# A change to a kernel

A Trainium2 kernel in raw Bass. Each change is traced through the code before it is run; then its result is given, and at the end why.

## The inputs

From the reference program:

~~~python
D_MODEL = 1024
BATCH = 1
SEQ = 512
DEPTH = 2
DEC_BATCH = 8
DEC_SEQ = 8
PAST_LEN = 2048
PAGE_SIZE = 128
N_A_LAYERS = DEPTH // 2
N_B_LAYERS = DEPTH - N_A_LAYERS
A_EXPAND = 128
A_HEADS = D_MODEL // A_EXPAND
A_DK = A_EXPAND
A_DV = D_MODEL // A_HEADS
A_CHUNK = 64
B_HEADS = 16
B_HEAD_DIM = D_MODEL // B_HEADS
Q_BLOCK = 128
D_FF = ((8 * D_MODEL // 3 + 255) // 256) * 256
RMS_EPS = 1e-6
MASK_VALUE = -1e30
MIN_F = 1e-30
kernel_name = 'hgrn2_fox_yoco_step'
F32 = jnp.float32
_drawn_inputs = setup_inputs
def setup_inputs(seed: int = 0) -> dict:
    key = jax.random.key(seed)
    ks = jax.random.split(key, 24)
    n_pages = PAST_LEN // PAGE_SIZE
    n_used = DEC_BATCH * n_pages
    n_pool = (5 * n_used + 3) // 4
    res = (2 * DEPTH) ** -0.5
    sd = D_MODEL ** -0.5
    def nrm(k, shape, s):
        return s * jax.random.normal(k, shape, F32)
    def gain(k, shape):
        return 1.0 + 0.05 * jax.random.normal(k, shape, F32)
    page_table = jax.random.permutation(ks[6], n_pool)[:n_used].reshape(DEC_BATCH, n_pages).astype(jnp.int32)
    return {
        'x_prompt': nrm(ks[0], (BATCH, SEQ, D_MODEL), 1.0),
        'x_sample': nrm(ks[1], (DEC_BATCH, DEC_SEQ, D_MODEL), 1.0),
        'state_hgrn': nrm(ks[2], (N_A_LAYERS, DEC_BATCH, A_HEADS, A_DK, A_DV), 0.5),
        'cache_k': nrm(ks[3], (n_pool, PAGE_SIZE, B_HEADS, B_HEAD_DIM), 1.0),
        'cache_v': nrm(ks[4], (n_pool, PAGE_SIZE, B_HEADS, B_HEAD_DIM), 1.0),
        'cache_logf': jax.nn.log_sigmoid(3.0 + jax.random.normal(ks[5], (n_pool, PAGE_SIZE, B_HEADS), F32)),
        'page_table': page_table,
        'a_norm': gain(ks[7], (N_A_LAYERS, D_MODEL)),
        'a_w_in': nrm(ks[8], (N_A_LAYERS, D_MODEL, 2 * A_HEADS * A_DK + 2 * A_HEADS * A_DV), sd),
        'a_lb': nrm(ks[9], (N_A_LAYERS, A_HEADS * A_DK), 0.5),
        'a_onorm': gain(ks[10], (N_A_LAYERS, A_DV)),
        'a_w_out': nrm(ks[11], (N_A_LAYERS, A_HEADS * A_DV, D_MODEL), sd * res),
        'kv_norm': gain(ks[12], (D_MODEL,)),
        'w_kvf': nrm(ks[13], (D_MODEL, 2 * B_HEADS * B_HEAD_DIM + B_HEADS), sd),
        'b_f': 3.0 + nrm(ks[14], (B_HEADS,), 0.1),
        'k_norm': gain(ks[15], (B_HEAD_DIM,)),
        'b_norm': gain(ks[16], (N_B_LAYERS, D_MODEL)),
        'b_wq': nrm(ks[17], (N_B_LAYERS, D_MODEL, B_HEADS * B_HEAD_DIM), sd),
        'q_norm': gain(ks[18], (N_B_LAYERS, B_HEAD_DIM)),
        'b_wo': nrm(ks[19], (N_B_LAYERS, B_HEADS * B_HEAD_DIM, D_MODEL), sd * res),
        'ffn_norm': gain(ks[20], (DEPTH, D_MODEL)),
        'w_gate_up': nrm(ks[21], (DEPTH, D_MODEL, 2 * D_FF), sd),
        'w_down': nrm(ks[22], (DEPTH, D_FF, D_MODEL), (D_FF ** -0.5) * res),
    }
def setup_inputs(seed=0):
    import zlib
    import numpy as np
    out = dict(_drawn_inputs(seed))
    spreads = {}
    factors = {'cache_logf': 2.934, 'a_onorm': 3.198, 'b_norm': 8.0, 'q_norm': 8.0}
    for name, (base, spread) in spreads.items():
        noise = np.random.default_rng([zlib.crc32(name.encode()), seed]).standard_normal(out[name].shape)
        drawn = base * np.exp(spread * noise) if base else spread * noise
        out[name] = __import__('jax').numpy.asarray(drawn.astype(out[name].dtype))
    for name, factor in factors.items():
        out[name] = (out[name] * factor).astype(out[name].dtype)
    return out
~~~

## The kernel

This version passes the check below. Parts that the changes do not touch are left out, as marked.

~~~python
from contextlib import ExitStack
import numpy as np
import concourse.bass as bass
from concourse import mybir
F32 = mybir.dt.float32
F32R = mybir.dt.float32r
I32 = mybir.dt.int32
ACT = mybir.ActivationFunctionType
ALU = mybir.AluOpType
AX = mybir.AxisListType
P = 128
D = 1024
# ... lines 13 to 1466 left out
                    key(n, 3)
                if n % 2 == 0 and 2 <= n <= KSTEPS:
                    group_max(n // 2 - 1)
                    if n % SEQ_STEPS == 0:
                        maximum(n // SEQ_STEPS - 1)
                if turned is not None and n < KSTEPS:
                    unit_copy(2 * turned + 1)
                for c in range(NB):
                    for half in range(2):
                        if n == prob_step(c, half):
                            probability(c, 2 * half + 1)
                    if n == prob_step(c, 1):
                        new_probabilities(c)
                        sums(c)
                for c in range(NB):
                    if n == out_step(c):
                        finish(c)
                if turned is not None and n >= KSTEPS:
                    unit_copy(2 * turned + 1)
                if t is not None:
                    unit_max(2 * t)
                    unit_max(2 * t + 1)
                if n < KSTEPS and n % SEQ_STEPS == TAIL_AT:
                    tail(n // SEQ_STEPS)
                if t is not None:
                    unit_scale(2 * t)
                    unit_scale(2 * t + 1)
                if n == 0:
                    queries(1)
                if n % SEQ_STEPS == 2 and 2 <= n // SEQ_STEPS + 1 < NB:
                    queries(n // SEQ_STEPS + 1)
            raw, high, low = (r[:, KD:2 * KD, :] for r in k.ring)
            dve.wait_ge(nextw["high"], 2)
            dve.tensor_tensor(low, raw, high.bitcast(F32), ALU.subtract).then_inc(nextw["second"], 1)
class Split:
    def __init__(self, k, oT, high, low):
        self.k, self.o, self.high, self.low = k, oT[:].rearrange("p (k n) -> p k n", n=T), high, low
        self.rounded, self.rest = k.sem("sr_high"), k.sem("sr_low")
    def scalar(self, act):
        for f in range(KD):
            act.activation(self.high[:, f, :], self.o[:, f, :], ACT.Copy).then_inc(self.rounded, 1)
    def vector(self, dve):
        for f in range(KD):
            dve.wait_ge(self.rounded, f + 1)
            dve.tensor_tensor(self.low[:, f, :], self.o[:, f, :], self.high[:, f, :].bitcast(F32), ALU.subtract).then_inc(self.rest, 1)
A22, A11, S1, S3, A12, S2, S4 = range(7)
def fast_products():
    return ((A11, 0, 0), (S1, 1, 2), (S2, 4, 0), (A12, 2, 1), (S3, 5, 0), (S4, 3, 2), (A22, 6, 0))
def trunk(k, name, gains, layer, w_first, split=None, heads=None, ready=0, begun=0, small=None, spilled=False):
    nc, ps, gain = k.nc, k.ps, gains[f"ffn{layer}"]
    e = {n: k.sem(f"{name}_{n}") for n in (
        "weighed", "high", "low", "used", "freed", "streamed", "squared", "added", "summed", "logged", "rstd", "xhigh", "xlow",
        "gated", "silu", "scaled", "product", "parthigh", "partlow", "poollow", "multiplied", "taken", "snapped", "gained", "crossed",
        "combhigh", "comblow")}
    loaded = [k.sem(f"{name}_loaded{s}") for s in range(2)]
    fetched, later = ([k.sem(f"{name}_{n}{s}") for s in range(2)] for n in ("fetched", "later"))
    sums = {x: [k.sem(f"{name}_sum{x}_{s}") for s in range(2)] for x in (S1, S2, S4)}
    restored = [k.sem(f"{name}_restored{f}") for f in range(KD)] if spilled else []
    chunks = [(0, 4), (4, 10), (10, 16), (16, KF)]
    C = len(chunks)
    ROWS = KD // 2
    UNITS = [("o", f) for f in range(KD)]
    for c, (first, end) in enumerate(chunks):
        UNITS += [("g", i) for i in range(first + (1 if c else 0), end)]
        if c < C - 1:
            UNITS += [("g", end)]
        UNITS += [("d", c, j) for j in range(ROWS)]
    TAIL = len(UNITS)
    if heads:
        UNITS += [("f", 0)] + [(g, j) for g in "qkv" for j in range(KD)]
    N = len(UNITS)
    sources = {"o": (w_first, 0), "f": (k.w["w_kvf"], 2 * D), "q": (k.w["b_wq"][0], 0), "k": (k.w["w_kvf"], 0), "v": (k.w["w_kvf"], D)}
    sh, sl = k.fh[:, 0:KD, :], k.fh[:, KD:2 * KD, :]
    def kind(n):
        return UNITS[n][0] if 0 <= n < N else ""
    def width(n):
        return BH if kind(n) == "f" else P
    def plain(n):
        return n if n < KD else KD + n - TAIL
    def bank(n):
# ... lines 1547 to 1553 stand in the diff
    SLOTS, AHEAD = 5, 3
    chunk_of = {i: c for c, (first, end) in enumerate(chunks) for i in range(first, end)}
    unit_at = {u: n for n, u in enumerate(UNITS)}
    def place(m, pos):
        return ps[:, BANKS[m % 2][PRODUCTS[pos][2]], 0:HALF]
    def pairs_of(n):
        if kind(n) == "g":
            return list(range(KD // 2))
        first, end = chunks[UNITS[n][1]]
        return list(range(first // 2, end // 2))
    def mixed(n):
        return UNITS[n - 1][1] if kind(n - 1) == "g" else None
    def own(n):
        return kind(n) == "d" and mixed(n) is not None and chunk_of[mixed(n)] == UNITS[n][1]
    def parted(n):
        if kind(n - 1) == "g":
            i = UNITS[n - 1][1]
            return i if i != chunks[chunk_of[i]][0] or i == 0 else None
        if kind(n - 1) == "d" and UNITS[n - 1][2] == ROWS - 1 and UNITS[n - 1][1] < C - 1:
            return chunks[UNITS[n - 1][1] + 1][0]
        return None
    take, snap = {}, {}
    for n in fast:
        m = n - KD
        if mixed(n) is not None:
            take[m - 1, 6] = len(take)
        for pos in range(S):
            if kind(n) == "d" or pos in (3, 4, 5):
                take[m, pos] = len(take)
            elif pos < 3:
                snap[m, pos] = len(snap)
    def wait_low(eng, s):
        m, pos = divmod(s - 1, S)
        pooled = m * len(POOLED) + sum(x <= pos for x in POOLED)
        if pooled:
            eng.wait_ge(e["poollow"], pooled)
        eng.wait_ge(e["partlow"], s - pooled)
    def combined(t):
        return 3 * (t // 2) + t % 2
    def crossings(t):
        return 4 * (t // 2) + t % 2
    with ExitStack() as st:
        sb = lambda n, shape, dt=F32: k.sb(st, f"{name}_{n}", shape, dt)
        wraw, wh, wl = k.ring
        flat = lambda ap: ap.rearrange("p k n -> p (k n)")
        rings = [flat(wraw[:])] + [flat(r[:]) for r in k.ring_plain]
        if small is None:
            small = sb("small", [P, 7 * T])
            up = k.fh_plain[:, 21 * T:22 * T]
        else:
            up = small[:, 7 * T:8 * T]
        gate = ps[:, 4:6, 0:HALF]
        kept = small[:, 0:2 * T].rearrange("p (s a n) -> p s a n", s=2, a=2)
        sq, up = small[:, 0:2 * T].rearrange("p (a n) -> p a n", a=2), up.rearrange("p (a n) -> p a n", a=2)
        even = small[:, 2 * T:2 * T + 3 * HALF].rearrange("p (b n) -> p b n", b=3)
        odd = small[:, 2 * T + 3 * HALF:6 * T].rearrange("p (b n) -> p b n", b=5)
        rstd = small[:, 6 * T:7 * T]
        if heads:
            heads.room(st, nc.alloc_sbuf_tensor_at("ai_parts", [P, 4, T], F32R, offset=nc.sbuf_base - 4 * 7 * T))
            heads.past.room(st, k.xT_at)
        else:
            turned, copied, stored, ended = (k.sem("y_" + n) for n in ("turned", "copied", "stored", "ended"))
            rows = [r[:, 0:5 * SEQ].rearrange("p (c n) -> p c n", c=5) for r in (k.xh_plain, k.xl_plain)]
        flat_h, flat_l = flat(k.fh[:]), flat(k.fl[:])
        XQ, HQ = KD // 2, 3
        rest = 2 * 3 * XQ * HALF
        slots = [[flat_l[:, rest + (part * SLOTS + s) * 4 * P:rest + (part * SLOTS + s + 1) * 4 * P] for s in range(SLOTS)] for part in range(2)]
        def blocks_of(t, part):
            if t < KD:
                most = flat((k.xh, k.xl)[part][:]).rearrange("p (b q n) -> p b q n", b=4, q=XQ)
                more = flat_l[:, part * 3 * XQ * HALF:(part + 1) * 3 * XQ * HALF].rearrange("p (b q n) -> p b q n", b=3, q=XQ)
                return most, more, t // 2
            h = flat_h[:, part * 7 * HQ * HALF:(part + 1) * 7 * HQ * HALF].rearrange("p (b q n) -> p b q n", b=7, q=HQ)
            i = t - KD
            return h[:, 0:4], h[:, 4:7], (i - chunks[chunk_of[i]][0]) // 2
        def combination(t, part, b):
            most, more, q = blocks_of(t, part)
            return most[:, b, q, :] if b < 4 else more[:, b - 4, q, :]
        def combinations(t, part, group):
            most, more, q = blocks_of(t, part)
# ... lines 1634 to 1655 left out
        with nc.Block() as block:
# ... lines 1657 to 1713 left out
            def _(pe):
# ... lines 1715 to 1757 left out
                def product(n, pos):
# ... lines 1759 to 1762 left out
                    if pos in POOLED:
                        pe.wait_ge(e["poollow"], m * len(POOLED) + POOLED.index(pos) + 1)
# ... lines 1765 to 1941 left out
            def _(pool):
# ... lines 1943 to 1956 left out
                for n in range(N):
                    if heads:
                        heads.past_gpsimd(pool, n - TAIL)
                    if n in fast:
                        for pos in POOLED:
# ... lines 1962 to 1975 left out
            def _(dve):
# ... lines 1977 to 1982 left out
                                      ).then_inc(e["weighed"], 1)
                def low_part(s):
                    if s >= S * F or s % S in POOLED:
                        return
                    m, pos = divmod(s, S)
                    dve.wait_ge(e["parthigh"], s + 1)
                    dve.tensor_tensor(slot(s, 1), operand(m, PRODUCTS[pos][0]), slot(s, 0).bitcast(F32), ALU.subtract).then_inc(e["partlow"], 1)
                def add(n):
                    x = halves(k.xT[:, n, :])
                    if spilled:
                        dve.wait_ge(restored[n], 16)
                    dve.wait_ge(e["used"], n + 1)
                    dve.tensor_tensor(x, x, out(n), ALU.add).then_inc(e["streamed"], 1)
                    dve.wait_ge(e["streamed"], n + 1)
                    dve.sem_inc(e["freed"], 1)
                def cross(t):
                    if t < KD:
                        dve.wait_ge(e["gained"], t + 1)
                    else:
                        dve.wait_ge(e["product"], t - KD + 1)
                    if t % 2 == 0:
                        dve.tensor_tensor(even[:, 2, :], even[:, 0, :], even[:, 1, :], ALU.subtract).then_inc(e["crossed"], 1)
                        return
                    dve.tensor_tensor(odd[:, 3, :], odd[:, 1, :], even[:, 1, :], ALU.subtract).then_inc(e["crossed"], 1)
                    dve.wait_ge(e["crossed"], crossings(t) + 1)
                    dve.scalar_tensor_tensor(odd[:, 2, :], odd[:, 3, :], -1.0, even[:, 0, :], ALU.mult, ALU.subtract).then_inc(e["crossed"], 1)
                    dve.wait_ge(e["crossed"], crossings(t) + 2)
                    dve.scalar_tensor_tensor(odd[:, 4, :], odd[:, 2, :], -1.0, odd[:, 0, :], ALU.mult, ALU.subtract).then_inc(e["crossed"], 1)
                def low_combinations(t, which):
                    g = groups(t)[which]
                    dve.wait_ge(e["combhigh"], combined(t) + which + 1)
                    dve.tensor_tensor(combinations(t, 1, g), source(g), combinations(t, 0, g).bitcast(F32), ALU.subtract
                                      ).then_inc(e["comblow"], 1)
                def accumulate(f):
                    dve.wait_ge(e["squared"], f + 1)
                    if f % KD > 1:
                        dve.wait_ge(e["added"], f // KD * (KD - 1) + f % KD - 1)
                    dve.tensor_tensor(rstd[:], rstd[:], sq[:, f % 2, :], ALU.add).then_inc(e["added"], 1)
                def low(f):
                    dve.wait_ge(e["xhigh"], f + 1)
                    dve.tensor_tensor(k.xl[:, f, :], k.xT[:, f, :], k.xh[:, f, :].bitcast(F32), ALU.subtract).then_inc(e["xlow"], 1)
                def evict(n, pos):
                    m, i = n - KD, UNITS[n][1]
                    before = {3: 0, 4: 1, 5: 2}
                    if kind(n) == "d":
                        j = UNITS[n][2]
                        tile, half = ((0, 0), (1, 1), (0, 1), (0, 0), (1, 1), (0, 1), (1, 0))[pos]
                        dst = k.xT[:, 2 * j + tile, half * HALF:(half + 1) * HALF]
                        if pos in before:
                            dve.wait_ge(e["taken"], take[m, before[pos]] + 1)
                    else:
                        tile = 1
                        src = {3: kept[:, i % 2, 0, :], 4: up[:, i % 2, :], 5: kept[:, i % 2, 1, :]}[pos]
                        dst = {3: gate[:, 0, :], 4: up[:, i % 2, :], 5: gate[:, 1, :]}[pos]
                        dve.wait_ge(e["snapped"], snap[m, before[pos]] + 1)
                    dve.wait_ge(e["multiplied"], S * m + pos + 1)
                    if kind(n) == "d":
                        src = dst
                    elif pos in (3, 5) and i > 0:
                        dve.wait_ge(e["scaled"], i)
                    dve.tensor_tensor(dst, src, place(m, pos), ALU.add if tile else ALU.subtract).then_inc(e["taken"], 1)
                def gated(n):
                    m, i = n - KD, UNITS[n][1]
                    dve.wait_ge(e["taken"], take[m, 5] + 1)
                    if i == 0:
                        dve.wait_ge(e["rstd"], 1)
                    dve.tensor_tensor(gate, gate, halves(rstd[:]), ALU.mult).then_inc(e["gated"], 1)
                def scale_gate(i):
                    dve.wait_ge(e["silu"], i + 1)
                    dve.tensor_tensor(kept[:, i % 2], gate, halves(rstd[:]), ALU.mult).then_inc(e["scaled"], 1)
                def multiply(i, m):
                    dst = odd if i % 2 else even
                    dve.wait_ge(e["scaled"], i + 1)
                    dve.wait_ge(e["comblow"], combined(KD + i))
                    dve.wait_ge(e["multiplied"], S * (m + 1))
                    dve.tensor_tensor(dst[:, 0, :], kept[:, i % 2, 0, :], place(m, 6), ALU.mult).then_inc(e["taken"], 1)
                    dve.tensor_tensor(dst[:, 1, :], kept[:, i % 2, 1, :], up[:, i % 2, :], ALU.mult).then_inc(e["product"], 1)
                if split:
                    split.vector(dve)
                for n in range(N):
# ... lines 2063 to 2068 stand in the diff
                            low_combinations(n, g)
                        if n > 0:
                            accumulate(n)
                    elif n in fast:
                        i, t = mixed(n), parted(n)
                        last = heads and n > TAIL - ROWS
                        for pos in range(S):
                            if pos == 0 and i is not None:
                                multiply(i, n - 1 - KD)
                                if own(n):
                                    cross(KD + t)
                            if kind(n) == "d" or pos in (3, 4, 5):
                                evict(n, pos)
                            if t is not None:
                                if pos == 1 and not own(n):
                                    cross(KD + t)
                                if pos == (1 if own(n) else 4):
                                    low_combinations(KD + t, 0)
                                if pos == (1 if own(n) else 6) and t % 2:
                                    low_combinations(KD + t, 1)
                            if last and pos in (1, 2):
                                low(2 * UNITS[n][2] - 3 + pos)
                            if kind(n) == "g" and pos == 5:
                                gated(n)
                            low_part(S * (n - KD) + pos + 2)
                            if last and pos in (3, 4) and 2 * UNITS[n][2] - 5 + pos > 0:
                                accumulate(KD + 2 * UNITS[n][2] - 5 + pos)
                            if n == TAIL - 1 and pos in (3, 5):
                                weigh(TAIL + (pos - 3) // 2)
                            if kind(n) == "g" and pos == 6:
                                scale_gate(UNITS[n][1])
                        if heads and n == TAIL - 1:
                            for f in (KD - 2, KD - 1):
                                low(f)
                            for f in (KD - 2, KD - 1):
                                accumulate(KD + f)
                    else:
                        weigh(n + 2)
                        if n == TAIL:
                            dve.wait_ge(e["rstd"], 2)
                        heads.copy_out(dve, n - TAIL, out(n), rstd, e["used"], plain(n) + 1, e["freed"])
                        heads.vector(dve, n - TAIL)
                if heads:
                    for n in range(N, N + 3):
                        heads.vector(dve, n - TAIL)
                else:
                    dve.wait_ge(turned, KD)
                    dve.tensor_copy(rows[1][0:NS, 4, SEQ - P:SEQ], ps[0:NS, turned_bank(KD - 1) + 1, 0:P]).then_inc(ended, 1)
class AttentionInputs:
    def __init__(self, k, row_stored, past, pages):
        self.k, self.row_stored, self.past, self.pages = k, row_stored, past, pages
        fh, fl = k.fh_plain, k.fl_plain
        self.kf, self.qf = fh[:, 0:KD * T], fh[:, KD * T:2 * KD * T]
        self.vrows, self.krows = (fl[:, i * 5 * D:(i + 1) * 5 * D].rearrange("p (c n) -> p c n", c=5) for i in range(2))
        self.sq = fh[:, 2 * KD * T:2 * KD * T + 4 * T].rearrange("p (a n) -> p a n", a=4)
        self.z, self.v = fh[0:BH, 2 * KD * T + 4 * T:2 * KD * T + 5 * T], fl[:, 10 * D:10 * D + 2 * T].rearrange("p (a n) -> p a n", a=2)
        self.raw = fl[:, 10 * D + 2 * T:10 * D + 4 * T].rearrange("p (a n) -> p a n", a=2)
        self.ab, self.lf = self.v[0:BH, 0, :], self.v[0:BH, 1, :]
        self.c4 = k.fl[:].rearrange("p k n -> p (k n)")[0:BH, 5 * D:5 * D + 4 * SEQ].rearrange("p (s n) -> p s n", s=4)
        self.units = [("f", 0)] + [(g, j) for g in "qkv" for j in range(KD)]
        self.first_value, self.group = 1 + 2 * KD, 4
    def room(self, st, parts):
        k = self.k
        self.sqh, self.sql = parts[:, 0:2, :], parts[:, 2:4, :]
        self.e = {n: k.sem("ai_" + n) for n in (
            "copied", "vcopied", "squared", "summed", "logged", "rstd", "scaled", "keysturned", "keyrows", "valturned", "valrows",
            "consts", "ones", "averaged", "sqhigh", "sqlow", "fz", "fbias", "fabs", "fexp", "fln", "flog", "fturned", "frows", "fcum", "fc", "fstored", "cstored")}
        self.lfrows, self.bf = k.sb(st, "ai_lfrows", [P, 5, BH]), k.sb(st, "ai_bf", [BH, 1])
        self.tri, self.ones, self.headmean = (k.sb(st, "ai_" + n, [P, P]) for n in ("tri", "ones", "headmean"))
        self.average = k.sb(st, "ai_average", [P, P], F32R)
    def head(self, n):
        return 0 <= n < len(self.units) and self.units[n][0] in "qk"
    def value(self, n):
        return self.first_value <= n < len(self.units)
    def flat(self, n):
        which, j = self.units[n]
        return (self.qf if which == "q" else self.kf)[:, j * T:(j + 1) * T]
    def loads(self, sp):
        k, e = self.k, self.e
        sp.dma_start(self.bf[:], k.w["b_f"].rearrange("(p o) -> p o", o=1), allow_slow_non_contiguous=True).then_inc(e["consts"], 16)
# ... lines 2149 to 2471 left out
~~~

## The check

Each version is built for the chip and then run in the instruction-level simulator with its race detector on. The run must end, and the outputs must be finite and agree with the reference within bounds. A version can fail by a data race, a semaphore race, a deadlock, NaN or inf, wrong values, a read of memory that it has not written, or a refusal by the build. The simulator fills memory that was never written with NaN and refuses most reads of bytes that still belong to an earlier tile. The race detector takes semaphore waits and drains, with what follows from them, as order. Queue order serves between TensorE's matmuls and transposes, except in the row-tile case below; on another engine it does not order a compute instruction's write after an earlier compute instruction's read, whatever the distance. It also counts as data races, when nothing orders them, two engines on one PSUM bank and 32-partition quadrant, reads included; two matmuls from different row tiles of one tiling mode into one bank and quadrant; and two Pool instructions in which different Q7 cores both read or both write the same 16 partitions, the cores being counted from each operand's start partition. A wait on an engine's compute instruction covers its earlier compute instructions. Most reads of SBUF or PSUM bytes last written under another tensor's name are refused, padding included.

## Change 1, to the kernel above

~~~diff
--- before.py
+++ after.py
@@ -1547,7 +1547,7 @@
         return 2 * (plain(n) % 2)
     PRODUCTS = fast_products()
     S = len(PRODUCTS)
-    POOLED = (1, 3, 5)
+    POOLED = ()
     fast = list(range(KD, TAIL))
     F = len(fast)
     BANKS = ((0, 1, 2), (3, 6, 7))
@@ -2063,6 +2063,7 @@
                     if kind(n) == "o":
                         if n == KD - 1:
                             low_part(0)
+                            low_part(1)
                         add(n)
                         cross(n)
                         for g in range(len(groups(n))):
~~~

### Trace

1. The diff in order. Hunk 1 sets `POOLED` from `(1, 3, 5)` to `()`, which touches semaphores `poollow` and `partlow`, the low halves `slot(s, 1)` for positions 1, 3 and 5, and everything that counts with `POOLED`. Hunk 2 adds `low_part(1)` after `low_part(0)` at `n == KD - 1` on the Vector queue: it reads `operand(0, S1)` and `slot(1, 0)`, writes `slot(1, 1)`, and increments `partlow`.

2. Is every low part now produced once, in order? Pool's loop `for pos in POOLED` has no trips, so Vector owns all of them. The guard `s % S in POOLED` never fires. With KD = 8 and S = 7, n = 7 gives s = 0 and 1. At n = 8, `low_part(S * (n - KD) + pos + 2)` gives 2..8 for pos 0..6. At n = 9 it gives 9..15. A middle fast unit with m = 20 gives 142..148. The last, m = F-1, gives 7F-5 up to 7F+1, and 7F and 7F+1 return through `s >= S * F`. Each s in 0..7F-1 is met exactly once. Without hunk 2, s = 1 would be missing; the added line supplies it.

3. Do the counts agree? In `wait_low`, `pooled = m * len(POOLED) + sum(...)` becomes 0, so no wait on `poollow` is issued and the other wait is `partlow >= s`. After the part with index s-1 Vector has made s increments. For s = 10 the old sum was m = 1, pos = 2: 3 + 1 = 4 pooled and 6 on Vector; now 0 and 10. The formula adapts. In `product`, `if pos in POOLED` is never true, so `POOLED.index` is not called. The alternative branch of `product` stands in the left-out lines, so its count cannot be read; the visible counts all derive from the tuple.

4. Can Vector write `slot(s, 1)` while TensorE still reads product s-5? There are five slots, so s = 5 reuses slot 0 and s = 8 reuses slot 3. `low_part` itself waits only on `parthigh >= s + 1`. The old Vector parts, for example s = 7 over slot 2 and s = 9 over slot 4, used that one wait too. The high half shares the slot and the same product reads it, so the ACT write of that half must follow that product, and its increment carries that order to Vector. The ACT code is left out. Slots rotate modulo 5 and positions modulo 7, so the old Vector parts already visited every slot; no slot is new to this engine.

5. Are S1, A12 and S4 ready when Vector reads them? The raw operand is what ACT rounded into `slot(s, 0)`, so `parthigh >= s + 1` follows its availability. Release of the ring bytes goes through `wait_low`, which now demands `partlow` to cover the moved reads, as step 3 shows. The instruction form is unchanged: fp32 operands in SBUF, two tensor inputs, the same `bitcast(F32)`, legal on Vector.

6. Does the early `low_part(1)` close a cycle? It stands before `add(7)` and waits for `parthigh >= 2`. A cycle would arise if ACT's part 1 came after ACT work that depends on `add(7)` or `cross(7)`. ACT's order is left out. `AHEAD = 3` suggests parts 0, 1 and 2 run early, but the placement is not printed. This remains the main uncertainty.

7. In the steady loop, at position s Vector waits for part s+2. Its high slot needs product s-3 finished, whose low part Vector issued five calls earlier. At pos 6 of a gate unit the new call for s+2 (next unit's position 1) precedes `scale_gate`, which waits for `silu`. The high part needs products only up to position 3 of the current unit, whose PSUM place needs evictions already issued. At pos 1 and 3 the new calls need products up to s-3, older still. Vector already waited on parts 0 and 2 of the next unit at pos 5 and pos 0, so an ACT queue running three ahead covers the ones between.

8. Could something have leaned on Pool's program order? With `heads`, `heads.past_gpsimd(pool, n - TAIL)` follows the fast units on Pool, and it used to follow Pool's low parts. Those bytes are now read and written by Vector. The past buffers and their waits are not printed, so no overlap can be shown. The trunk without heads has no such work. On the Vector side, `low_part` only gains same-kind neighbours that write other slots, with a distance of five and a TensorE read between reuses.

9. Weighing: the coverage of s is exact, the printed semaphore arithmetic follows the tuple, and slot and ring protection still go through `parthigh` and `wait_low`. The riskiest new access is `low_part(1)` before `add(7)`, closed for data by `dve.wait_ge(e["parthigh"], s + 1)`; a deadlock there is the first alternative, and a race from lost Pool ordering the second. The forecast is a pass, with Vector carrying more work.

Verdict before the run: it passes the check (chance of passing: 77 in 100).

### Result

The version passed the check. It also gave the right result on a Trainium2 chip.

## Why change 1 passed

A near version read memory that it had not written, or went out of bounds:

~~~text
RuntimeError: Attempt to read data for sbuf tensor f_l (id: 67) accessed memory that's potentially conflicting with
  - hg_gate (line 67, 
~~~

From that version to this one:

~~~diff
--- before.py
+++ after.py
@@ -2064,4 +2064,5 @@
                         if n == KD - 1:
                             low_part(0)
+                            low_part(1)
                         add(n)
                         cross(n)
~~~

Emptying `POOLED` makes Vector the only writer of the low halves. The break was likeliest at the start. `low_part(S * (n - KD) + pos + 2)` first runs at n = 8, pos 0, with part 2, so parts 0 and 1 must come earlier. In the passing kernel `low_part(0)` supplied part 0, and Pool's `for pos in POOLED` supplied part 1. Here Pool's loop has no trips, and the added `low_part(1)` fills the gap. With it, parts 0 to 7F-1 each come once and in order, so part s-1 brings `partlow` to s, the value `wait_low` asks for once `pooled` is 0.

The near version lacks only that line. Nothing then writes `slot(1, 1)` until part 6 reuses its slot; the slots lie in `flat_l`, a view of `k.fl`. Part 2 makes the second `partlow` increment, so a wait for 2 no longer proves part 1. The simulator's message reports a read of `f_l` that conflicts with `hg_gate`, whose bytes share that space. The reader is likely the product at m = 0, pos 1; the message prints no instruction. The rule, that most reads of bytes last written under another tensor's name are refused, comes from the check and the message. The count comes from the code.

The trace in hindsight. Step 2 decided it: "Without hunk 2, s = 1 would be missing". Its ranges 0 and 1, 2..8, 9..15, 142..148 and 7F-5 to 7F+1 recount correctly, as does step 3's split of 10 into 4 and 6. Step 8 holds in "follows the fast units on Pool": `heads.past_gpsimd(pool, n - TAIL)` stands first in every trip, but in the fast ones `n - TAIL` is negative and it issues nothing. Steps 4 to 7 lean on left-out ACT, `operand` and `slot` code; step 6's early placement from `AHEAD = 3` was a guess. The pass settles the doubts over a cycle at `low_part(1)` and over lost Pool order for this build.

To carry over. When work split between two engines by position moves to one that runs a fixed number of parts ahead, list the part numbers its start-up and loop calls produce, and check that none of those taken over is missing.
